# A change to a kernel

A Trainium2 kernel in raw Bass. Each change is traced through the code before it is run; then its result is given, and at the end why.

## The inputs

From the reference program:

~~~python
D_MODEL = 1024
BATCH = 1
SEQ = 256
DEPTH = 2
CTX_LEN = 256
GRID_W = 64
GLA_HEADS = 4
GLA_DK = 64
GLA_DV = 128
GLA_KW = GLA_HEADS * GLA_DK
GLA_VW = GLA_HEADS * GLA_DV
DECAY_RANK = 16
GATE_NORMALIZER = 16.0
CHUNK = 64
CONV_CH = D_MODEL - GLA_VW
CONV_K = 3
MIX_W = GLA_VW + CONV_CH
PROJ_SIZES = (GLA_KW, GLA_KW, GLA_VW, GLA_VW, DECAY_RANK, DECAY_RANK, CONV_CH, CONV_CH, CONV_CH)
PROJ_W = sum(PROJ_SIZES)
D_FF = 2816
N_EXPERTS = 8
TOP_K = 2
D_FF_EXPERT = 3584
N_DENSE = (DEPTH + 1) // 2
N_MOE = DEPTH // 2
EPS = 1e-6
kernel_name = "hybrid_gla_shortconv_moe_dit"
_drawn_inputs = setup_inputs
def setup_inputs(seed: int = 0) -> dict:
    key = jax.random.key(seed)
    ks = iter(jax.random.split(key, 32))
    nrm = lambda shape, scale: jax.random.normal(next(ks), shape, jnp.float32) * scale
    gain = lambda shape: 1.0 + nrm(shape, 0.02)
    d = D_MODEL
    return {
        "x": nrm((BATCH, SEQ, d), 1.0),
        "c": nrm((BATCH, d), 1.0),
        "ctx": nrm((BATCH, CTX_LEN, d), 1.0),
        "c_ctx": nrm((d,), 1.0),
        "w_mod": nrm((DEPTH, d, 6 * d), d ** -0.5),
        "b_mod": nrm((DEPTH, 6 * d), 0.02),
        "g_mix_pre": gain((DEPTH, d)),
        "g_mix_post": gain((DEPTH, d)),
        "w_in": nrm((DEPTH, d, PROJ_W), d ** -0.5),
        "w_decay": nrm((DEPTH, 2, DECAY_RANK, GLA_KW), DECAY_RANK ** -0.5),
        "b_decay": nrm((DEPTH, 2, GLA_KW), 0.5),
        "gla_norm": gain((DEPTH, GLA_DV)),
        "conv_w": nrm((DEPTH, CONV_K, CONV_CH), CONV_K ** -0.5),
        "w_out": nrm((DEPTH, MIX_W, d), MIX_W ** -0.5),
        "g_ffn_pre": gain((DEPTH, d)),
        "g_ffn_post": gain((DEPTH, d)),
        "w1": nrm((N_DENSE, d, D_FF), d ** -0.5),
        "w3": nrm((N_DENSE, d, D_FF), d ** -0.5),
        "w2": nrm((N_DENSE, D_FF, d), D_FF ** -0.5),
        "w_router": nrm((N_MOE, d, N_EXPERTS), d ** -0.5),
        "e_w1": nrm((N_MOE, N_EXPERTS, d, D_FF_EXPERT), d ** -0.5),
        "e_w3": nrm((N_MOE, N_EXPERTS, d, D_FF_EXPERT), d ** -0.5),
        "e_w2": nrm((N_MOE, N_EXPERTS, D_FF_EXPERT, d), D_FF_EXPERT ** -0.5),
    }
def setup_inputs(seed=0):
    import zlib
    import numpy as np
    out = dict(_drawn_inputs(seed))
    spreads = {}
    factors = {'gla_norm': 4.047}
    for name, (base, spread) in spreads.items():
        noise = np.random.default_rng([zlib.crc32(name.encode()), seed]).standard_normal(out[name].shape)
        drawn = base * np.exp(spread * noise) if base else spread * noise
        out[name] = __import__('jax').numpy.asarray(drawn.astype(out[name].dtype))
    for name, factor in factors.items():
        out[name] = (out[name] * factor).astype(out[name].dtype)
    return out
~~~

## The kernel

This version passes the check below. Parts that the changes do not touch are left out, as marked.

~~~python
# ... lines 1 to 5 stand in the diff
F32 = mybir.dt.float32
BF16 = mybir.dt.bfloat16
F32R = mybir.dt.float32r
I32 = mybir.dt.int32
# ... lines 10 to 15 stand in the diff
D = 1024
KD = D // P
CTX, SEQ = 256, 256
TOK = CTX + SEQ
TT = SEQ // P
DEPTH = 2
HEADS, DK, DV = 4, 64, 128
# ... lines 23 to 35 left out
COL = {"qk": 0, "v": 512, "g": 1024, "a": 1536, "B": 1568, "C": 2080, "h": 2592}
BM, GMP, GMO, GFP, GFO, BD, GN, CW, CC, CX = 0, 48, 56, 64, 72, 80, 84, 85, 97, 105
VROWS = 113
MODS = {"start": ((0, 0), (0, 1), (0, 2), (0, 3)), "keys": ((0, 4), (0, 5)), "added": ((0, 6), (0, 7)),
# ... lines 40 to 42 left out
SLOTS = 4
# ... lines 44 to 46 left out
ROWS_AT = HIGH_AT + 3 * KD * P
RINGW = ROWS_AT + 1024
UNITS = 2 * JF
PAIRS = KD // 2
IN_UNITS = []
# ... lines 52 to 162 left out
def plan():
    uses = []
    turn = [0]
    def use(name, bank, *chunks):
        uses.append((name, bank, chunks))
    def rot():
        turn[0] += 1
        return (turn[0] - 1) % 4
    def mods(place, banks=None):
        at = [0]
        def nxt():
            at[0] += 1
            return rot() if banks is None else banks[(at[0] - 1) % len(banks)]
        chunks = MODS[place]
        for n, ch in enumerate(chunks):
            use(("mrow", *ch), nxt(), ("mod", *ch))
            if n:
                use(("mcol", *chunks[n - 1]), nxt())
        use(("mcol", *chunks[-1]), nxt())
# ... lines 182 to 195 stand in the diff
            use(("ssq", 2 * L), 4)
            mods("entry1", (6, 7))
        for m in range(RT):
            use(("q", L, m), rot(), ("qk", L))
        for m in range(RT):
            use(("k", L, m), rot(), ("qk", L))
        use(("a", L), rot(), ("a", L))
        for i in range(4):
            use(("z", L, i), rot())
        if L == 0:
            use(("vec", 1), 7)
        for g in range(NG):
            use(("v", L, g), rot(), ("v", L))
        for b in blocks:
            use(("P", L, 0, b), 4 + b)
        for s in range(len(LEVELS)):
            if s < 2:
                use(("g", L, 2 * s), rot(), ("g", L))
                use(("g", L, 2 * s + 1), rot(), ("g", L))
            else:
                for w in "ChB":
                    use((w, L, s - 2), rot(), (w, L))
            for b in blocks:
                use(("P", L, s + 1, b), 4 + b)
        mods("keys1" if L else "keys", (turn[0] % 4, (turn[0] + 1) % 4))
        for i in range(4):
            use(("kt", L, i), 4 + i)
# ... lines 223 to 245 left out
        use(("ssq", 2 * L + 1), 5)
        if L == 0:
            mods("entry", (6, 7))
            for j in range(JF):
                use(("ffg", j), rot(), ("ff", j // 2))
                use(("ffu", j), rot(), ("ff", j // 2))
            for half in range(2):
                for m in range(4):
                    use(("y2", 4 * half + m), 4 + m if half == 0 else rot(), *[("w2", half, i) for i in range(3)])
            use(("yss", 1), 4)
            mods("second", (5, 6, 7))
    for i in range(2):
        use(("gate", i), (4, 7)[i])
    use(("lg",), 6)
    for i in range(4):
        use(("ht", i), rot())
    use(("pos",), 7)
    for i in range(4):
        use(("out", i), (0, 1, 4, 5)[i])
    return uses
def hybrid_backbone(nc, x, c, ctx_in, c_ctx, w_mod, b_mod, g_mix_pre, g_mix_post, w_in, w_decay, b_decay, gla_norm,
# ... lines 267 to 269 left out
    chunk_order, chunk_last = [], {}
    count = [0] * 8
    for n, (name, bank, chunks) in enumerate(uses):
        tile_at[name], bank_of[name], nth_of[name] = n, bank, count[bank]
        count[bank] += 1
        for ch in chunks:
# ... lines 276 to 281 stand in the diff
    chunk_order.insert(chunk_order.index(("mod", *MODS["residual"][0])), ("ff", 0))
    for half in range(2):
        for i in range(2):
            chunk_last["w2", half, i] = tile_at["y2", 4 * half] - 3 + i
    slot_sum = [0] * SLOTS
    chunk_value, slot_of, chunk_before = {}, {}, {}
    last_chunk = [None] * SLOTS
# ... lines 289 to 295 stand in the diff
        def sb(name, shape, dt=F32):
            return stack.enter_context(nc.sbuf_tensor(name, shape, dt))
        def sem(name):
            return stack.enter_context(nc.semaphore(name))
# ... lines 300 to 304 left out
        xT = sb("xT", [P, KD, TOK])
# ... lines 306 to 318 left out
        vecs = sb("vecs", [P, DEPTH, VROWS])
        modv = sb("modv", [P, DEPTH, 6, KD, 2])
# ... lines 321 to 343 left out
        mrow = ring[:, ROWS_AT:ROWS_AT + 512]
# ... lines 345 to 377 left out
        before = part(6400, P)
# ... lines 379 to 392 left out
        vrow = part(13824, DEPTH, P)
# ... lines 394 to 404 left out
        def slot(name, of=ring):
            i = slot_of[name]
            return of[:, i * CHUNKW:(i + 1) * CHUNKW]
        tile_ready = sem("tile_ready")
        mod_order = [name[1:] for name, _, _ in uses if name[0] == "mrow"]
# ... lines 410 to 415 stand in the diff
        vrow_clear = sem("vrow_clear")
        iota_done = sem("iota_done")
        consts_done = sem("consts_done")
        csil_ready = sem("csil_ready")
# ... lines 420 to 423 left out
        mod_ready = sem("mod_ready")
# ... lines 425 to 509 left out
        def wait_tile(eng, name):
            eng.wait_ge(tile_ready, tile_at[name] + 1)
        def wait_drained(eng, name):
            eng.wait_ge(drained[bank_of[name]], nth_of[name] + 1)
        def drains(ins, name):
            ins.then_inc(drained[bank_of[name]], 1)
        def bank(name):
            return ps[bank_of[name]]
# ... lines 518 to 525 left out
        def in_chunk(u):
            kind, L, i = IN_UNITS[u]
            return ("wo", L, i // 4) if kind == "y" else (kind, L)
        def in_words(u, of=ring):
            kind, L, i = IN_UNITS[u]
# ... lines 531 to 538 left out
        def wait_used(eng, u):
            kind, L, i = IN_UNITS[u]
# ... lines 541 to 546 left out
            else:
                wait_tile(eng, (kind, L, i))
# ... lines 549 to 592 left out
        def rows(w, a, n):
            return w[:, a:a + n].rearrange("(k p) n -> p k n", p=P)
# ... lines 595 to 603 left out
        def _(sp):
            for t in range(NG):
                src = ctx_in[0] if t < 2 else x[0]
                sp.dma_start(xrow[:, t, :], src[(t % 2) * P:(t % 2 + 1) * P, :]).then_inc(rows_in, 16)
            for ch in chunk_order:
                before_ = chunk_before[ch]
                if before_ is not None and before_[0] == "w2" and before_[2] < 2:
                    sp.wait_ge(w2_used, before_[1] * (JF - 1) + 8 * (before_[2] + 1))
                elif before_ is not None:
                    sp.wait_ge(tile_ready, chunk_last[before_] + 1)
                kind = ch[0]
# ... lines 615 to 621 stand in the diff
                elif kind in COL:
                    sp.dma_start(d3, rows(w_in[ch[1]], COL[kind], 512)).then_inc(full, 16)
                elif kind == "wo":
                    sp.dma_start(d3, rows(w_out[ch[1]], 512 * ch[2], 512)).then_inc(full, 16)
                elif kind == "ff":
                    d4 = dst.rearrange("p (w k n) -> p w k n", w=2, k=KD)
                    sp.dma_start(d4[:, 0], rows(w1[0], 256 * ch[1], 256)).then_inc(full, 16)
                    sp.dma_start(d4[:, 1], rows(w3[0], 256 * ch[1], 256)).then_inc(full, 16)
                else:
                    k0 = 8 * ch[2]
                    nk = min(8, JF - k0)
                    src = rows(w2[0][k0 * P:(k0 + nk) * P], 512 * ch[1], 512)
                    sp.dma_start(d3[:, 0:nk], src).then_inc(full, 16)
            for e in range(NE):
                expert = slice(0, 1)
                if e:
                    sp.wait_ge(order_ready, 1)
                    expert = bass.ds(sp.value_load(queue_i[0:1, 1, e:e + 1], min_val=0, max_val=NE - 1), 1)
                for key in ORDER:
                    s, turn_ = piece(e, key)
                    if turn_ == 0 and s < 2 * SLOTS:
                        sp.wait_ge(tile_ready, chunk_last[last_chunk[s // 2]] + 1)
                    elif turn_ == 0:
                        wait_tile(sp, ("mcol", 1, 11) if s == ESLOTS - 3 else ("y", 1, KD - 1))
                    else:
                        wait_free(sp, e * PER + PLACE[key] - ESLOTS)
                    dst = piece_words(e, key)
                    kind, n, i = key
                    if kind == "gu":
# ... lines 651 to 654 left out
                        sp.dma_start(dst.rearrange("p (k n) -> p k n", k=tiles), src).then_inc(piece_in[s], 16)
                    else:
                        r0 = n * BLK + i * 2 * P
                        src = e_w2[0, expert, r0:r0 + 2 * P, :].rearrange("e (p k) n -> p (e k n)", k=2)
                        sp.dma_start(dst, src).then_inc(piece_in[s], 16)
            for i in range(4):
                wait_drained(sp, ("out", i))
                sp.dma_start(out[0, (i // 2) * P:(i // 2 + 1) * P, (i % 2) * 512:(i % 2 + 1) * 512],
                             osb[:, i // 2, (i % 2) * 512:(i % 2 + 1) * 512]).then_inc(stored, 16)
            sp.wait_ge(stored, 64)
        @block.gpsimd
        def _(pool):
# ... lines 667 to 671 left out
            wait_drained(pool, ("y", DEPTH - 1, 0))
# ... lines 673 to 677 left out
        def _(pe):
            at = [0]
            def begin(name, ahead=0):
                assert tile_at[name] == at[0] + ahead, name
                if nth_of[name]:
                    pe.wait_ge(drained[bank_of[name]], nth_of[name])
                return bank(name)
# ... lines 685 to 687 left out
            def weights(ch, **dims):
                pe.wait_ge(chunk_in[slot_of[ch]], chunk_value[ch])
# ... lines 690 to 694 left out
            def add_square(name, k, tiles, n):
                if k == 0 and nth_of[name]:
                    pe.wait_ge(drained[bank_of[name]], nth_of[name])
                pe.wait_ge(sq_ready, nsq[0] + 1)
                ins = pe.matmul(bank(name)[:, 0:n], ones[:], sq[:, nsq[0] % 2, 0:n],
                                start=(k == 0), stop=(k == tiles - 1))
                if k < tiles - 1:
                    ins.then_inc(sq_used, 1)
                else:
                    assert tile_at[name] == at[0], name
                    end(ins)
                nsq[0] += 1
            def last_square(name, n):
                acc = begin(name)
                pe.wait_ge(sq_used, squares_used[name] + KD - 1)
                pe.matmul(acc[:, 0:n], ones[:], tmp[:, 0, 0:n], start=True, stop=False)
                nsq[0] += KD
                pe.wait_ge(sq_ready, nsq[0])
                end(pe.matmul(acc[:, 0:n], ones[:], sq[:, (nsq[0] - 1) % 2, 0:n], start=False, stop=True))
# ... lines 714 to 723 left out
            def mod_rows(layer, i):
                acc = begin(("mrow", layer, i))
                w = weights(("mod", layer, i))
                for kk in range(2):
                    for g in range(4):
                        k = 4 * kk + g
                        ins = pe.matmul(acc[32 * g:32 * g + 32, :], csil[:, k, :], w[:, k, :],
                                        start=(kk == 0), stop=(kk == 1), skip_group_check=True)
                end(ins)
            def mod_cols(layer, i):
                acc = begin(("mcol", layer, i))
                wait_drained(pe, ("mrow", layer, i))
                for m in range(4):
                    ins = pe.transpose(acc[:, m * P:(m + 1) * P], mrow[:, m * P:(m + 1) * P], ident[:])
                end(ins)
# ... lines 739 to 749 left out
            def project_in(name, unit, c0):
                acc = begin(name)
                high, low = in_unit(unit)
# ... lines 753 to 771 left out
            def vectors(L):
                pe.wait_ge(consts_in[L], 16 * 10)
                acc = begin(("vec", L))
# ... lines 775 to 777 left out
            pe.wait_ge(rows_in, 16 * NG)
            for k in range(KD):
                acc = begin(("xt", k))
                for t in range(NG):
# ... lines 782 to 795 stand in the diff
                n = TOK - c0
                groups = range(c0 // P, NG)
                if L:
# ... lines 799 to 806 stand in the diff
                              low[:, k % 2, i * P:(i + 1) * P]) for i, job in enumerate(jobs)]
                    ins = row_products(2 * L * KD + k, tiles, in_high[:, k, :], x_low[:, k, :], k == 0, k == KD - 1)
                    if k % 2 and k < KD - 1:
                        ins.then_inc(pair_used, 1)
                acc = begin(("a", L))
# ... lines 812 to 821 left out
                pe.wait_ge(wdec_in, 16 * 4 * DEPTH)
                for i in range(4):
                    acc = begin(("z", L, i))
# ... lines 825 to 828 left out
                accs = []
                for k in range(KD):
                    if k % 2 == 0:
                        high, low = in_unit(("v", L, k // 2))
                    for g in range(NG):
                        if k == 0:
                            accs.append(begin(("v", L, g), g))
# ... lines 836 to 842 left out
                def scores(s, key, query):
                    for pair in range(c0 // (2 * P), 2):
                        accs = [begin(("P", L, s, 2 * pair + odd), odd) for odd in range(2)]
# ... lines 846 to 898 left out
                for pairs in ((0,), (1,)) if L == 0 else ((0, 1),):
                    heads = [2 * r + p for r in pairs for p in range(2)]
                    accs = {h: begin(("o", L, h), 2 * L + i) for i, h in enumerate(heads)}
# ... lines 902 to 938 left out
                accs = []
# ... lines 940 to 949 left out
                if L == 0:
                    mods("entry")
                    first = range(3)
                    accs = [begin(unit_tile(u), u) for u in first]
# ... lines 954 to 965 left out
                    for half in range(2):
                        accs = []
# ... lines 968 to 1318 left out
        def _(act):
# ... lines 1320 to 1339 left out
            def step(ins):
                steps[0] += 1
                ins.then_inc(astep, 1)
                return steps[0]
            def square(src, n):
                i = n_sq[0]
                if i >= 2:
                    act.wait_ge(*sq_free[i - 2])
                act.activation(sq[:, i % 2, 0:n], src, ACT.Square).then_inc(sq_ready, 1)
                n_sq[0] += 1
            def inverse_rms(name, n, width):
                wait_tile(act, name)
                i = n_rs[0]
                if i >= 2:
                    act.wait_ge(*rs_free[i - 2])
                r = rs[:, i % 2, 0:n]
                drains(act.activation(r, bank(name)[:, 0:n], ACT.Ln, scale=1.0 / width, bias=eps[:]), name)
                wait_drained(act, name)
# ... lines 1358 to 1370 stand in the diff
                            ins = act.activation(high[:, k, cols], hT[:, k, cols], ACT.Identity,
                                                 scale=scale[:, k, w:w + 1], bias=shift[:, k, w:w + 1])
                        ins.then_inc(high_row, 1)
                    for w, cols in halves:
                        ins = act.activation(hT[:, k, cols], hT[:, k, cols], ACT.Identity,
                                             scale=scale[:, k, w:w + 1], bias=shift[:, k, w:w + 1])
                    ins.then_inc(h_ready, 1)
            def output_high(m):
                u = IN_AT_UNIT["y", 1, m]
                ch = in_chunk(u)
                act.wait_ge(chunk_in[slot_of[ch]], chunk_value[ch])
                wait_used(act, u - 3)
                act.copy(in_high_words(u), in_words(u)).then_inc(y1_high, 1)
            def gated(name, m, layer, s, c0):
                gate = modv[:, layer, s, m]
                src = bank(name)
                if c0 == 0:
                    act.activation(hT[:, m, 0:CTX], src[:, 0:CTX], ACT.Identity, scale=gate[:, 0:1])
                drains(act.activation(hT[:, m, CTX:], src[:, CTX - c0:TOK - c0], ACT.Identity, scale=gate[:, 1:2]), name)
# ... lines 1390 to 1419 stand in the diff
                v = vecs[:, L, :]
                if L:
                    for k in range(KD):
                        act.wait_ge(res_ready, (2 * L - 1) * KD + k + 1)
                        square(xT[:, k, :], TOK)
                    inverse_rms(("ssq", 2 * L), TOK, D)
                    take_rows(*MODS["entry1"])
                modulate(2 * L, L, 0, 0, in_high)
                if L == 0:
                    for layer in range(DEPTH):
                        load_decay(layer)
                    load_vectors(1)
                for m in range(RT):
                    wait_tile(act, ("q", L, m))
                    drains(act.mul(qT[:, m, c0:], bank(("q", L, m))[:, 0:n], DK ** -0.5), ("q", L, m))
                for m in range(RT):
                    wait_tile(act, ("k", L, m))
                    drains(act.copy(kT[:, m, :], bank(("k", L, m))[:]), ("k", L, m))
                for i in range(4):
                    wait_tile(act, ("z", L, i))
                    drains(act.activation(la[:, i // 2, i % 2, :], bank(("z", L, i))[:], ACT.Identity,
                                          bias=v[:, BD + i:BD + i + 1]), ("z", L, i))
# ... lines 1442 to 1450 left out
                act.activation(lvl[:, 0], lvl[:, 0], ACT.Ln, bias=one[:]).then_inc(lnz_ready, 1)
                for g in range(NG):
                    wait_tile(act, ("v", L, g))
                    drains(act.copy(vtok[:, g, :], bank(("v", L, g))[:]), ("v", L, g))
                for s in range(len(LEVELS)):
# ... lines 1456 to 1459 left out
                    if s < 2:
                        for m in (2 * s, 2 * s + 1):
                            wait_tile(act, ("g", L, m))
                            drains(act.copy(mixT[:, m, c0:], bank(("g", L, m))[:, 0:n]), ("g", L, m))
                    else:
# ... lines 1465 to 1467 left out
                        drains(act.copy(tmp[:, 0, 0:n], bank(("C", L, s - 2))[:, 0:n]), ("C", L, s - 2))
# ... lines 1469 to 1471 left out
                wait_tile(act, ("P", L, len(LEVELS), 3))
# ... lines 1473 to 1480 left out
                for i in range(4):
                    wait_tile(act, ("kt", L, i))
                    g0 = 2 * (i % 2)
                    drains(act.copy(kdt[:, i // 2, g0:g0 + 2, :],
# ... lines 1485 to 1523 left out
                if L == 0:
                    for j in range(JF):
# ... lines 1526 to 1528 left out
                        drains(act.activation(tmp[:, j % 2, :], bank(("ffg", j))[:], ACT.Silu), ("ffg", j))
# ... lines 1530 to 1539 left out
            for i in range(2):
                wait_tile(act, ("gate", i))
                drains(act.copy(gate_rows[:, 4 * i:4 * i + 4, :],
# ... lines 1543 to 1545 left out
            for i in range(4):
                wait_tile(act, ("ht", i))
                drains(act.copy(htok[:, i // 2, (i % 2) * 512:(i % 2 + 1) * 512], bank(("ht", i))[:]), ("ht", i))
            act.wait_ge(route_ready, 1)
            def take_gather(e, to):
                act.wait_ge(gather_ready, 2 * e + 2)
                act.copy(to[:, 4:8, :], ps[5][:].rearrange("p (m t) -> p m t", m=4)).then_inc(xsel_scalar, 1)
            def few(e):
# ... lines 1554 to 1556 left out
                for blocks in SPANS:
# ... lines 1558 to 1564 left out
                    for b in blocks:
                        act.wait_ge(turn_ready, e * STEPS + 2 * b + 2)
                        act.copy(eh[:, b % 2, 0:256], ps[6 + b % 2][:, 0:256]).then_inc(eh_ready, 2)
            def few_end(e):
                act.wait_ge(y_ready, STEPS * (e + 1))
                act.copy(yslot[0:FEW, 0:512], ps[0][0:FEW, :]).then_inc(y_scalar, STEPS)
            def mid(e):
                narrow_next = act.mark_branch_hint_location()
                def split(n):
                    if n < PER:
# ... lines 1575 to 1579 left out
                        act.copy(highs[at_ % HIGHS], piece_words(e, ORDER[n])).then_inc(high_ready, 1)
# ... lines 1581 to 1587 left out
                def turned(b):
                    act.wait_ge(turn_ready, e * STEPS + 2 * b + 2)
                    act.copy(eh_high[:, b % 2, :], ps[6 + b % 2][:]).then_inc(eh_ready, 2)
# ... lines 1591 to 1602 left out
                act.copy(yslot[:, 0:512], ps[0][:]).then_inc(y_scalar, STEPS)
                return narrow_next
            def big(e):
                act.sem_inc(high_ready, PER)
                take_gather(e, xsel)
                for blocks in SPANS:
# ... lines 1609 to 1614 left out
                    for t in range(2):
                        for b in blocks:
                            act.wait_ge(turn_ready, e * STEPS + big_step(b, t) + 1)
                            act.copy(big_eh[:, 2 * t + b % 2, :], ps[6 + b % 2][:]).then_inc(eh_ready, 1)
# ... lines 1619 to 1621 left out
            def rest():
# ... lines 1623 to 1628 left out
                act.activation(token_sums[:, 4:6], token_sums[:, 4:6], ACT.Ln, scale=1.0 / D,
                               bias=eps[:]).then_inc(token_ln, 1)
# ... lines 1631 to 1634 left out
        def _(dve):
            steps = [0]
            n_rs = [0]
            def step(ins):
                steps[0] += 1
                ins.then_inc(vstep, 1)
                return steps[0]
            def wait_step(n=None):
                dve.wait_ge(vstep, steps[0] if n is None else n)
# ... lines 1644 to 1653 left out
            for s, half in enumerate(LEVELS):
# ... lines 1655 to 1661 left out
            step(dve.tensor_scalar(band, iota_r, -0.5, None, ALU.is_gt))
            for edge in range(RANK, P, RANK):
                wait_step()
                step(dve.scalar_tensor_tensor(out=band, in0=iota_r, scalar=edge - 0.5, in1=band, op0=ALU.is_gt,
                                              op1=ALU.subtract))
# ... lines 1667 to 1675 stand in the diff
                return dve.tensor_tensor(dst, src, high, ALU.subtract)
            def split_unit(u):
                ch = ("ff", u // 4)
                dve.wait_ge(chunk_in[slot_of[ch]], chunk_value[ch])
                if 3 <= u < 6:
                    wait_tile(dve, ("y", 0, KD - 1))
                elif u >= 6:
# ... lines 1683 to 1686 left out
            def split_step(d):
                half, k = d // JF, d % JF
                ch = ("w2", half, k // 8)
                w = slot(ch).rearrange("p (k n) -> p k n", k=KD)[:, k % 8, :]
                w_low = slot(ch, ring_r).rearrange("p (k n) -> p k n", k=KD)[:, k % 8, :]
                if d in (2, 3):
                    wait_tile(dve, unit_tile(UNITS - 1))
                dve.wait_ge(chunk_in[slot_of[ch]], chunk_value[ch])
# ... lines 1695 to 1699 left out
                dve.wait_ge(vstep, steps[0] - 1)
                low_part(ff_low[d % 4], ffh[:, k, :], ff_high[d % 4].bitcast(F32)).then_inc(w2_split, 1)
                wait_step()
                low_part(w_low, w, w2_high[d % 4].bitcast(F32)).then_inc(w2_split, 1)
            def split_in(*units):
# ... lines 1705 to 1711 stand in the diff
                    wait_step()
                    low_part(in_words(u, ring_r), in_words(u), in_high_words(u).bitcast(F32)).then_inc(in_split, 1)
            def output_low(*tiles):
                for m in tiles:
# ... lines 1716 to 1722 left out
            def low_row(norm, k, low, high):
                dve.wait_ge(h_ready, KD * norm + k + 1)
                low_part(low[:, k, :], hT[:, k, :], high[:, k, :].bitcast(F32)).then_inc(x_split, 1)
            def divide(dst, src, r):
                dve.tensor_tensor(dst, src, r, ALU.mult).then_inc(scaled, 1)
# ... lines 1728 to 1731 left out
            def normalise(norm, c0, split=None, between=()):
                r = inverse(TOK - c0)
                for k in range(KD):
                    divide(hT[:, k, c0:], xT[:, k, c0:], r)
                    if split and k >= 2:
                        low_row(norm, k - 2, *split)
                    if k == 5:
                        split_in(*between)
# ... lines 1740 to 1742 left out
            def add_branch(post, names, c0):
# ... lines 1744 to 1748 left out
                for k in range(KD):
# ... lines 1750 to 1752 left out
                    dve.tensor_tensor(xT[:, k, c0:], xT[:, k, c0:], hT[:, k, c0:], ALU.add).then_inc(res_ready, 1)
            def add_one_square(name, k, n):
                acc = tmp[:, 0, 0:n]
                i = first_square[name] + k
                dve.wait_ge(sq_ready, i + 1)
                if k == 0:
                    ins = dve.tensor_copy(acc, sq[:, i % 2, 0:n])
                else:
                    dve.wait_ge(sq_used, squares_used[name] + k)
                    ins = dve.tensor_tensor(acc, acc, sq[:, i % 2, 0:n], ALU.add)
                ins.then_inc(sq_used, 1)
            def add_squares(name, n, between):
                for k in range(KD - 1):
                    add_one_square(name, k, n)
                    between(k)
            def take_mods(*chunks):
                for layer, i in chunks:
                    name = ("mcol", layer, i)
                    s, k0 = i // 2, 4 * (i % 2)
                    wait_drained(dve, ("vec", layer))
                    wait_tile(dve, name)
                    part_ = bank(name)[:].rearrange("p (m g j) -> p m j g", m=4, g=4)[:, :, 0:2, :]
                    dst = modv[:, layer, s, k0:k0 + 4, :]
                    drains(dve.tensor_reduce(dst, part_, AX_X, ALU.add), name)
                    wait_drained(dve, name)
                    bias = vecs[:, layer, BM + 4 * i:BM + 4 * i + 4].unsqueeze(2).broadcast_to([P, 4, 2])
                    gain = {1: GMP, 2: GMO, 4: GFP, 5: GFO}.get(s)
                    ins = dve.tensor_tensor(dst, dst, bias, ALU.add)
                    if gain is None:
                        ins.then_inc(mod_ready, 1)
                    else:
                        step(ins)
                        wait_step()
                        g = vecs[:, layer, gain + k0:gain + k0 + 4].unsqueeze(2).broadcast_to([P, 4, 2])
# ... lines 1787 to 1805 stand in the diff
                n = TOK - c0
                v = vecs[:, L, :]
                if L:
                    normalise(2 * L, 0, (x_low, in_high), (("qk", 1, 3),))
                    split_in(("v", 1, 0), ("v", 1, 1))
                    take_mods(*MODS["entry1"])
                wait_tile(dve, ("a", L))
                acc = bank(("a", L))
                step(dve.tensor_scalar(a2[:, 0, :], acc[:], rank_rows[:, 0:1], None, ALU.mult))
                drains(dve.tensor_scalar(a2[:, 1, :], acc[:], rank_rows[:, 1:2], None, ALU.mult), ("a", L))
                wait_step()
                split_in(("v", L, 2), ("v", L, 3))
# ... lines 1818 to 1823 left out
                for r in range(RT):
                    step(dve.tensor_tensor_scan(cum[:, 0, r, :], first0[:], la[:, 0, r, :], 0.0, ALU.mult, ALU.add))
                    step(dve.tensor_tensor_scan(cum[:, 1, r, ::-1], last0[:, ::-1], la[:, 1, r, ::-1], 0.0,
                                                ALU.mult, ALU.add))
# ... lines 1828 to 1838 left out
                        wait_tile(dve, ("P", L, s - 1, 3))
# ... lines 1840 to 1844 left out
                def take_scores(s):
                    for b in range(c0 // P, 4):
# ... lines 1847 to 1849 left out
                        if s == 0:
                            same = ident[:].unsqueeze(1).broadcast_to([P, 4, P])
                            drains(dve.scalar_tensor_tensor(out=att[:, b], in0=acc, scalar=2.0, in1=same,
                                                            op0=ALU.mult, op1=ALU.mult), name)
                        else:
                            wait_drained(dve, ("P", L, s - 1, b))
                            mask = masks[:, s - 1, :].unsqueeze(1).broadcast_to([P, 4, P])
                            drains(dve.copy_predicated(att[:, b], mask, acc), name)
                def conv(i):
# ... lines 1859 to 1862 left out
                    drains(dve.tensor_tensor(u, tmp[:, 0, 0:n], bank(dve_h)[:, 0:n], ALU.mult), dve_h)
                    wait_drained(dve, dve_h)
                    y = mixT[:, HEADS + i, c0:]
                    dve.tensor_scalar(y, u, v[:, CW + 4 + i:CW + 5 + i], None, ALU.mult).then_inc(conv_read, 1)
# ... lines 1867 to 1882 left out
                    drains(dve.tensor_tensor(y, y, bank(dve_b)[:, 0:n], ALU.mult), dve_b)
# ... lines 1884 to 1889 left out
                for s in range(len(LEVELS)):
# ... lines 1891 to 1894 left out
                    for side, t in ((0, qT), (1, kT)):
                        dve.wait_ge(decay_ready, 2 * (len(LEVELS) * L + s) + side + 1)
                        buf = lvl[:, s % 2, side, :, c0:]
                        dve.tensor_tensor(buf, buf, t[:, :, c0:], ALU.mult).then_inc(level_ready, 1)
# ... lines 1899 to 1902 left out
                wait_tile(dve, ("P", L, len(LEVELS) - 1, 3))
# ... lines 1904 to 1908 left out
                for d in range(2):
                    dve.wait_ge(state_exp, 6 * L + d + 1)
                    dve.tensor_tensor(lvl[:, 0, d], lvl[:, 0, d], kT, ALU.mult).then_inc(state_ops, 1)
                take_scores(len(LEVELS))
                for d in range(2):
                    dve.wait_ge(state_exp, 6 * L + d + 3)
                    dve.tensor_tensor(lvl[:, 1, d, :, c0:], lvl[:, 1, d, :, c0:], qT[:, :, c0:],
                                      ALU.mult).then_inc(state_ops, 1)
# ... lines 1917 to 1921 left out
                for d in range(2):
                    order = list(range(NCH)) if d == 0 else list(range(3, -1, -1)) + list(range(NCH - 1, 3, -1))
                    seen = set()
                    for at_, ch in enumerate(order):
# ... lines 1926 to 1933 left out
                        for r in range(RT):
                            add = acc[:, (2 * j + r) * DV:(2 * j + r + 1) * DV]
# ... lines 1936 to 1946 left out
                            if closes and r == RT - 1:
                                drains(ins, name)
# ... lines 1949 to 1958 left out
                def head(h):
# ... lines 1960 to 1964 left out
                    drains(dve.tensor_tensor(t, r, bank(name)[:, 0:n], ALU.mult), name)
                    wait_drained(dve, name)
                    dve.wait_ge(gate_ready, HEADS * L + h + 1)
                    dve.scalar_tensor_tensor(out=mixT[:, h, c0:], in0=t, scalar=v[:, GN:GN + 1], in1=mixT[:, h, c0:],
                                             op0=ALU.mult, op1=ALU.mult).then_inc(mix_ready, 1)
# ... lines 1970 to 1976 left out
                if L == 0:
                    split_in(("y", L, 0), ("y", L, 1))
                head(2)
                if L == 0:
                    split_in(("y", L, 2))
                head(3)
                if L == 0:
                    take_mods(*MODS["outputs"])
                def units_between(k):
                    if k + 3 < KD:
                        if L:
                            output_low(k + 3)
                        else:
                            split_in(("y", L, k + 3))
                    if L == 0 and k == KD - 3:
                        for u in range(3):
                            split_unit(u)
                add_squares(("yss", 2 * L), n, units_between)
                add_branch(2 * L, lambda k: ("y", L, k), c0)
                take_mods(*MODS["residual" if L == 0 else "last"])
                if L:
                    dve.wait_ge(mod_ready, 12 * DEPTH)
                    for k in range(KD):
                        ins = dve.tensor_scalar(gate_diag[:, k, :], ident[:], modv[:, 1, 5, k, 1:2], None, ALU.mult)
                    ins.then_inc(gate_diag_ready, 1)
                normalise(2 * L + 1, c0, None if L else (x_low, x_high))
                if L == 0:
                    take_mods(*MODS["entry"])
                    for j in range(JF):
# ... lines 2006 to 2013 left out
                        drains(dve.tensor_tensor(ffh[:, j, :], tmp[:, j % 2, :], bank(("ffu", j))[:], ALU.mult),
                               ("ffu", j))
                    for d in range(2, 2 * JF):
                        split_step(d)
                        if d in range(JF + 5, JF + 13, 2):
                            add_one_square(("yss", 1), (d - JF - 5) // 2, TOK)
                    wait_step_used(dve, 2 * JF - 3)
                    split_in(("qk", 1, 0), ("qk", 1, 1), ("qk", 1, 2))
                    add_branch(1, lambda k: ("y2", k), 0)
                    take_mods(*MODS["second"])
# ... lines 2024 to 2030 left out
            drains(dve.tensor_copy(lg, bank(("lg",))[:, 0:TT * NE].rearrange("p (t e) -> p t e", t=TT)), ("lg",))
# ... lines 2032 to 2070 left out
            drains(dve.tensor_copy(cnt_i[:], acc[:, 2 * NE:3 * NE]), ("pos",))
# ... lines 2072 to 2077 left out
            def select(e):
                if e >= 2:
                    dve.wait_ge(sum_done, 4 * (e - 1))
                for t in range(TT):
# ... lines 2082 to 2085 left out
                    dve.tensor_scalar(selw[:, e % 2, t, :], slotno, one_hot, part_of,
                                      ALU.is_equal, ALU.mult).then_inc(sel_ready, 1)
# ... lines 2088 to 2136 left out
            def add_slots(e, banks=NEAR_SUMS):
                for i, (t, half) in enumerate(SUMS):
# ... lines 2139 to 2141 left out
                    dve.tensor_tensor(y, y, acc[:], ALU.add).then_inc(sum_done, 1)
            def few(e):
# ... lines 2144 to 2150 left out
                for b in range(NB):
# ... lines 2152 to 2154 left out
                    for q in range(2):
                        cols = slice(q * 256, (q + 1) * 256)
                        dve.tensor_tensor(hid[H * q:H * q + H, b % 2, 0:256], esg[H:2 * H, b % 2, cols],
                                          narrow_bank(b)[H:2 * H, cols], ALU.mult).then_inc(hid_ready, 1)
# ... lines 2159 to 2168 left out
            def mid(e):
# ... lines 2170 to 2177 left out
                def gate(b):
# ... lines 2179 to 2182 left out
                    dve.tensor_tensor(hid[:, b % 2, :], esg[:, b % 2, :], up_bank(b)[:],
                                      ALU.mult).then_inc(hid_ready, 2)
# ... lines 2185 to 2210 left out
            def big(e):
# ... lines 2212 to 2220 left out
                def add(s):
# ... lines 2222 to 2235 left out
                for s, blocks in enumerate(SPANS):
                    for t in range(2):
                        for b in blocks:
# ... lines 2239 to 2242 left out
                            dve.tensor_tensor(big_hid[:, 2 * t + b % 2, :], esg[:, b % 2, :], up[:],
                                              ALU.mult).then_inc(hid_ready, 1)
# ... lines 2245 to 2257 left out
            def rest():
                def gate_row(i):
                    cols = slice((i % 2) * 512, (i % 2 + 1) * 512)
                    dve.wait_ge(sum_done, 4 * (NE - 1) + SUMS.index((i // 2, i % 2)) + 1)
                    dve.tensor_tensor(osb[:, i // 2, cols].rearrange("p (k n) -> p k n", k=4),
                                      yacc[:, i // 2, cols].rearrange("p (k n) -> p k n", k=4),
                                      gate_rows[:, 4 * (i % 2):4 * (i % 2) + 4, :], ALU.mult).then_inc(y_gated, 1)
# ... lines 2265 to 2268 left out
                dve.tensor_reduce(token_sums[:, 4:6], sums_, AX_X, ALU.add).then_inc(token_sum_ready, 1)
# ... lines 2270 to 2272 left out
                for i in range(4):
# ... lines 2274 to 2276 left out
                    drains(dve.scalar_tensor_tensor(out=osb[:, i // 2, cols], in0=osb[:, i // 2, cols],
# ... lines 2278 to 2296 left out
~~~

## The check

Each version is built for the chip and then run in the instruction-level simulator with its race detector on. The run must end, and the outputs must be finite and agree with the reference within bounds. A version can fail by a data race, a semaphore race, a deadlock, NaN or inf, wrong values, a read of memory that it has not written, or a refusal by the build. The simulator fills memory that was never written with NaN and refuses most reads of bytes that still belong to an earlier tile. The race detector takes semaphore waits and drains, with what follows from them, as order. Queue order serves between TensorE's matmuls and transposes, except in the row-tile case below; on another engine it does not order a compute instruction's write after an earlier compute instruction's read, whatever the distance. It also counts as data races, when nothing orders them, two engines on one PSUM bank and 32-partition quadrant, reads included; two matmuls from different row tiles of one tiling mode into one bank and quadrant; and two Pool instructions in which different Q7 cores both read or both write the same 16 partitions, the cores being counted from each operand's start partition. A wait on an engine's compute instruction covers its earlier compute instructions. Most reads of SBUF or PSUM bytes last written under another tensor's name are refused, padding included.

## Change 1, to the kernel above

~~~diff
--- before.py
+++ after.py
@@ -1,5 +1,4 @@
 from contextlib import ExitStack
-from itertools import islice
 import numpy as np
 import concourse.bass as bass
 from concourse import mybir
@@ -10,6 +9,7 @@
 U8 = mybir.dt.uint8
 ALU = mybir.AluOpType
 ACT = mybir.ActivationFunctionType
+SILU = "silu_and_others"
 LOG_AND_EXP = "natural_log_exp_and_others"
 AX_X = mybir.AxisListType.X
 P = 128
@@ -182,14 +182,11 @@
     use(("vec", 0), 6)
     for k in range(KD):
         use(("xt", k), rot())
-    start = MODS["start"]
-    for n, ch in enumerate(start):
-        use(("mrow", *ch), rot(), ("mod", *ch))
-        if n:
-            use(("mcol", *start[n - 1]), rot())
-        if n == 2:
+    for q, ch in enumerate(MODS["start"]):
+        use(("mrow", *ch), 5, ("mod", *ch))
+        use(("mcol", *ch), 6 + q % 2)
+        if q == 0:
             use(("ssq", 0), 4)
-    use(("mcol", *start[-1]), rot())
     for L in range(DEPTH):
         blocks = range(4) if L == 0 else range(2, 4)
         if L:
@@ -276,6 +273,8 @@
             if ch not in chunk_last:
                 chunk_order.append(ch)
             chunk_last[ch] = n
+    chunk_order.remove(("qk", 0))
+    chunk_order.insert(1, ("qk", 0))
     chunk_order.remove(("ff", 0))
     chunk_order.remove(("qk", 1))
     chunk_order.insert(chunk_order.index(("mod", *MODS["second"][0])), ("qk", 1))
@@ -289,7 +288,7 @@
     for ch in chunk_order:
         i = min(range(SLOTS), key=lambda s: -1 if last_chunk[s] is None else chunk_last[last_chunk[s]])
         slot_of[ch], chunk_before[ch], last_chunk[i] = i, last_chunk[i], ch
-        slot_sum[i] += 32 if ch[0] == "ff" else 16
+        slot_sum[i] += 32 if ch[0] == "ff" or ch[1:] in MODS["start"] else 16
         chunk_value[ch] = slot_sum[i]
     sums = [(name, 1 if name[0] == "oss" else KD) for name, _, _ in uses if name[0] in ("ssq", "oss", "yss")]
     with ExitStack() as stack:
@@ -410,6 +409,7 @@
         drained = [sem(f"bank{i}_drained") for i in range(8)]
         chunk_in = [sem(f"chunk_in{i}") for i in range(SLOTS)]
         rows_in = sem("rows_in")
+        pair_in = [sem(f"pair_in{p}") for p in range(PAIRS - 1)]
         consts_in = [sem(f"consts_in{i}") for i in range(DEPTH)]
         router_in = sem("router_in")
         wdec_in = sem("wdec_in")
@@ -615,7 +615,17 @@
                 dst = slot(ch)
                 full = chunk_in[slot_of[ch]]
                 d3 = dst.rearrange("p (k n) -> p k n", k=KD)
-                if kind == "mod":
+                if ch == ("qk", 0):
+                    continue
+                elif kind == "mod" and ch[1:] in MODS["start"]:
+                    p = ch[2]
+                    for half in range(2):
+                        sp.dma_start(d3[:, :, 256 * half:256 * (half + 1)],
+                                     rows(w_mod[0], D * half + 256 * p, 256)).then_inc(full, 16)
+                    qk = slot(("qk", 0)).rearrange("p (k n) -> p k n", k=KD)[:, 2 * p:2 * p + 2]
+                    qk_in = pair_in[p] if p < PAIRS - 1 else chunk_in[slot_of["qk", 0]]
+                    sp.dma_start(qk, rows(w_in[0][2 * p * P:(2 * p + 2) * P], COL["qk"], 512)).then_inc(qk_in, 16)
+                elif kind == "mod":
                     sp.dma_start(d3, rows(w_mod[ch[1]], 512 * ch[2], 512)).then_inc(full, 16)
                 elif kind == "a":
                     sp.dma_start(d3[:, :, 0:2 * RANK], rows(w_in[ch[1]], COL["a"], 2 * RANK)).then_inc(full, 16)
@@ -782,14 +792,9 @@
                     ins = pe.transpose(acc[:, t * P:(t + 1) * P], xrow[:, t, k * P:(k + 1) * P], ident[:])
                 end(ins)
             pe.wait_ge(csil_ready, 2)
-            start = MODS["start"]
-            for n, ch in enumerate(start):
-                mod_rows(*ch)
-                if n:
-                    mod_cols(*start[n - 1])
-                for k in range(3 * n, min(3 * n + 3, KD)):
-                    add_square(("ssq", 0), k, KD, TOK)
-            mod_cols(*start[-1])
+            mod_rows(*MODS["start"][0])
+            mod_cols(*MODS["start"][0])
+            last_square(("ssq", 0), TOK)
             pe.wait_ge(router_in, 16)
             for L in range(DEPTH):
                 c0 = first_col(L)
@@ -799,8 +804,15 @@
                     square_sum(("ssq", 2 * L), KD, TOK)
                     mods("entry1")
                 jobs = [("q", L, m, c0) for m in range(RT)] + [("k", L, m, 0) for m in range(RT)]
-                accs = [begin(job[0:3], i) for i, job in enumerate(jobs)]
+                late = MODS["start"][1:] if L == 0 else ()
+                if late:
+                    mod_rows(*late[0])
+                accs = [begin(job[0:3], i + (2 * len(late) - 1 if late else 0)) for i, job in enumerate(jobs)]
                 for k in range(KD):
+                    if late and k in (1, 3, 5):
+                        mod_cols(*late[k // 2])
+                    elif late and k in (2, 4):
+                        mod_rows(*late[k // 2])
                     if k % 2 == 0:
                         high, low = in_unit(("qk", L, k // 2))
                     tiles = [(accs[i][:, 0:TOK - job[3]], job[3], high[:, k % 2, i * P:(i + 1) * P],
@@ -1358,13 +1370,17 @@
                 act.activation(r, r, ACT.Exp, scale=-0.5).then_inc(rs_ready, 1)
                 n_rs[0] += 1
             def wait_mods(layer, s):
-                act.wait_ge(mod_ready, 12 * layer + 2 * s + 2)
+                act.wait_ge(mod_ready, len(MODS["start"]) + 12 * layer + 2 * s + 2)
             def modulate(norm, layer, s, c0, high=None):
                 scale, shift = modv[:, layer, s + 1], modv[:, layer, s]
                 halves = [(1, slice(CTX, TOK))] if c0 else [(0, slice(0, CTX)), (1, slice(CTX, TOK))]
                 for k in range(KD):
-                    if k in (0, 4):
-                        act.wait_ge(mod_ready, 12 * layer + 2 * s + 3 + k // 4)
+                    if norm == 0 and k % 2 == 0:
+                        if k:
+                            take_rows(MODS["start"][k // 2])
+                        act.wait_ge(mod_ready, k + 2)
+                    elif norm and k in (0, 4):
+                        act.wait_ge(mod_ready, len(MODS["start"]) + 12 * layer + 2 * s + 3 + k // 4)
                     act.wait_ge(scaled, 2 * KD * norm + k + 1)
                     if high is not None:
                         for w, cols in halves:
@@ -1390,30 +1406,27 @@
             def take_vectors(L):
                 wait_tile(act, ("vec", L))
                 drains(act.copy(vecs[:, L, :], bank(("vec", L))[:, 0:VROWS]), ("vec", L))
+            act.preload_act_table_set(SILU)
             take_vectors(0)
             wait_drained(act, ("vec", 0))
             act.wait_ge(consts_done, 1)
             act.activation(csil[:, :, 0], vecs[:, 0, CC:CC + 8], ACT.Silu).then_inc(csil_ready, 1)
             act.activation(csil[:, :, 1], vecs[:, 0, CX:CX + 8], ACT.Silu).then_inc(csil_ready, 1)
-            act.preload_act_table_set(LOG_AND_EXP)
             def take_rows(*chunks):
                 for layer, i in chunks:
                     wait_tile(act, ("mrow", layer, i))
                     if (layer, i) != (0, 0):
                         wait_tile(act, ("mcol", *mod_order[mod_order.index((layer, i)) - 1]))
                     drains(act.copy(mrow, bank(("mrow", layer, i))[:]), ("mrow", layer, i))
-            start_squares = iter(range(KD))
-            def start_square(n):
-                for k in islice(start_squares, n):
-                    wait_drained(act, ("xt", k))
-                    square(xT[:, k, :], TOK)
-            start_square(2)
-            for n, ch in enumerate(MODS["start"]):
-                take_rows(ch)
-                if n < 2:
-                    start_square(3)
-                elif n == 2:
-                    inverse_rms(("ssq", 0), TOK, D)
+            for k in range(KD):
+                if k % 2 == 0:
+                    wait_tile(act, ("xt", k + 1))
+                    drains(act.copy(xT[:, k + 1, :], bank(("xt", k + 1))[:]), ("xt", k + 1))
+                wait_drained(act, ("xt", k))
+                square(xT[:, k, :], TOK)
+            take_rows(MODS["start"][0])
+            act.preload_act_table_set(LOG_AND_EXP)
+            inverse_rms(("ssq", 0), TOK, D)
             for L in range(DEPTH):
                 c0 = first_col(L)
                 n = TOK - c0
@@ -1667,9 +1680,6 @@
             wait_step()
             step(dve.tensor_scalar(rank_rows[:, 0:1], band, -1.0, None, ALU.mult))
             step(dve.tensor_scalar(band, band, 1.0, None, ALU.add))
-            for k in range(KD):
-                wait_tile(dve, ("xt", k))
-                drains(dve.tensor_copy(xT[:, k, :], bank(("xt", k))[:]), ("xt", k))
             def high_part(dst, src):
                 return dve.tensor_copy(dst, src)
             def low_part(dst, src, high):
@@ -1705,7 +1715,10 @@
                 for unit in units:
                     u = IN_AT_UNIT[unit]
                     ch = in_chunk(u)
-                    dve.wait_ge(chunk_in[slot_of[ch]], chunk_value[ch])
+                    if unit[0:2] == ("qk", 0) and unit[2] < PAIRS - 1:
+                        dve.wait_ge(pair_in[unit[2]], 16)
+                    else:
+                        dve.wait_ge(chunk_in[slot_of[ch]], chunk_value[ch])
                     if u >= 3:
                         wait_used(dve, u - 3)
                     step(high_part(in_high_words(u), in_words(u)))
@@ -1787,19 +1800,46 @@
                         add = 1.0 if s in (1, 4) else 0.0
                         dve.scalar_tensor_tensor(out=dst, in0=dst, scalar=add, in1=g, op0=ALU.add,
                                                  op1=ALU.mult).then_inc(mod_ready, 1)
+            def take_pair(p):
+                name = ("mcol", 0, p)
+                wait_drained(dve, ("vec", 0))
+                wait_tile(dve, name)
+                part_ = bank(name)[:].rearrange("p (m g j) -> p m j g", m=4, g=4)[:, :, 0:2, :]
+                dst = [modv[:, 0, s, 2 * p:2 * p + 2, :] for s in range(2)]
+                step(dve.tensor_reduce(dst[1], part_[:, 2:4], AX_X, ALU.add))
+                drains(dve.tensor_reduce(dst[0], part_[:, 0:2], AX_X, ALU.add), name)
+                bias = [vecs[:, 0, BM + KD * s + 2 * p:BM + KD * s + 2 * p + 2].unsqueeze(2).broadcast_to([P, 2, 2])
+                        for s in range(2)]
+                wait_step()
+                step(dve.tensor_tensor(dst[1], dst[1], bias[1], ALU.add))
+                wait_drained(dve, name)
+                dve.tensor_tensor(dst[0], dst[0], bias[0], ALU.add).then_inc(mod_ready, 1)
+                wait_step()
+                g = vecs[:, 0, GMP + 2 * p:GMP + 2 * p + 2].unsqueeze(2).broadcast_to([P, 2, 2])
+                dve.scalar_tensor_tensor(out=dst[1], in0=dst[1], scalar=1.0, in1=g, op0=ALU.add,
+                                         op1=ALU.mult).then_inc(mod_ready, 1)
+            for k in range(0, KD, 2):
+                wait_tile(dve, ("xt", k))
+                drains(dve.tensor_copy(xT[:, k, :], bank(("xt", k))[:]), ("xt", k))
+                if k:
+                    add_one_square(("ssq", 0), k // 2 - 1, TOK)
+            for k in range(KD // 2 - 1, KD - 1):
+                add_one_square(("ssq", 0), k, TOK)
+            split_in(("qk", 0, 0))
+            take_pair(0)
             for k in range(KD):
                 wait_drained(dve, ("xt", k))
-            take_mods(*MODS["start"][0:2])
             r = inverse(TOK)
             for k in range(3):
                 divide(hT[:, k, :], xT[:, k, :], r)
-            take_mods(*MODS["start"][2:4])
             for p in range(PAIRS):
-                split_in(("qk", 0, p))
                 for k in (2 * p, 2 * p + 1):
                     low_row(0, k, x_low, in_high)
                     if k + 3 < KD:
                         divide(hT[:, k + 3, :], xT[:, k + 3, :], r)
+                if p < PAIRS - 1:
+                    take_pair(p + 1)
+                    split_in(("qk", 0, p + 1))
             split_in(("v", 0, 0), ("v", 0, 1))
             for L in range(DEPTH):
                 c0 = first_col(L)
~~~

### Trace

1. Hunks in order.
- The `islice` import goes and `SILU` is added.
- `plan()`: start `mrow` tiles move to bank 5, `mcol` to banks 6 and 7, and `("ssq", 0)` stays on bank 4 after the first `mcol`.
- `chunk_order`: `("qk", 0)` moves to index 1.
- `slot_sum`: a second condition now gives 32.
- New semaphores `pair_in[0..2]`.
- SP: start mods load in two DMAs, with a two-row-tile piece of qk after each.
- PE: one start mod first, `last_square`, and the other three mods inside the q/k loop.
- ACT: `wait_mods` and `modulate` thresholds; odd `xt` tiles are drained here; table preloads move.
- DVE: `xt` copies move, `split_in` waits on `pair_in`, and `take_pair` replaces `take_mods` at the start.

2. Plan against PE order. The plan gives mrow0, mcol0, ssq, mrow1, mcol1, mrow2, mcol2, mrow3, mcol3, q. PE issues mrow0, mcol0, `last_square`, mrow1, then begins q/k with `i + (2 * len(late) - 1)`, which is ahead by 5. Exactly five tiles remain: mcol1, mrow2, mcol2, mrow3, mcol3. In the loop k=1 does mcol1, k=2 mrow2, k=3 mcol2, k=4 mrow3, k=5 mcol3. The assertion `tile_at[name] == at[0] + ahead` holds.

3. Slots at the start. The order is mod0, qk0, mod1, mod2, mod3. The first four take slots 0, 1, 2, 3. mod3 takes the slot whose last chunk is used earliest, slot 0, with mod0 before it. SP waits for mrow0's tile, which PE produces without needing mod3. The qk pieces 0 to 2 raise `pair_in[p]` by 16. Piece 3 raises `chunk_in[1]` by 16, and `chunk_value` for qk0 is 16. These agree.

4. Can the interleaving of ACT, DVE and PE block?
- DVE does `split_in(qk,0,0)` and `take_pair(0)`, which raises `mod_ready` to 2.
- ACT at k=0 waits for `k + 2` = 2 and passes. It makes rows 0 and 1.
- DVE's `low_row` 0 and 1 follow, and divides for k=3 and k=4 are issued.
- PE runs k=0, then mcol1, which needs ACT's drain of mrow1. ACT takes that at k=2, after mrow1 was issued.
- DVE's `take_pair(1)` raises the count to 4; ACT at k=2 waits for 4.
- The last trip, k=6, waits for 8, and `take_pair(3)` supplies it.
No cycle appears here.

5. Square path. ACT makes eight squares, DVE folds seven through `add_one_square` into `tmp[:, 0]`, and PE's `last_square` adds the eighth. The old `add_square` raised `sq_used` seven times and the new path also does seven. The tables `first_square`, `squares_used` and `sq_free` are filled in lines left out, so nothing is claimed of them.

6. PSUM at the start. `take_pair` reads bank 6 or 7 after `wait_tile`. It drains on its second `tensor_reduce`, the later of the two reads. DVE reads even `xt` tiles and ACT odd ones, on different rotating banks. PE's `begin` waits on `drained` before reusing a bank. The two adds and the `scalar_tensor_tensor` in `take_pair` each follow a `wait_step` or `wait_drained`.

7. `chunk_value` arithmetic: `slot_sum[i] += 32 if ch[0] == "ff" or ch[1:] in MODS["start"] else 16`. Which other chunks satisfy the second condition? `MODS["start"]` is `((0, 0), (0, 1), (0, 2), (0, 3))`. The test carries no check that `ch[0] == "mod"`.
- `("qk", 0)[1:]` is `(0,)`: not in the set.
- `("mod", 0, 4)[1:]` is `(0, 4)`: not in the set.
- `("wo", L, i // 4)` from `in_chunk` gives `("wo", 0, 0)` and `("wo", 0, 1)`, whose tails `(0, 0)` and `(0, 1)` are in the set.
- `("w2", half, i)` with half 0 and i = 0, 1, 2 gives `(0, 0)`, `(0, 1)`, `(0, 2)`, also in the set.

8. What does SP actually add for these? Its split branch is guarded by `kind == "mod" and ch[1:] in MODS["start"]`, so wo goes to `elif kind == "wo":` with one DMA and `.then_inc(full, 16)`. w2 likewise adds 16. Thus `chunk_value["wo", 0, 0]` is 16 above what its slot's semaphore holds once that chunk has landed.

9. Can a later chunk in the slot supply the missing 16? The wait is in `split_in`: `dve.wait_ge(chunk_in[slot_of[ch]], chunk_value[ch])`, reached through `split_in(("y", L, 0), ("y", L, 1))` at L=0. The next chunk in that slot makes SP wait on `tile_ready` for `chunk_last[before_] + 1`, a tile that uses wo. PE cannot produce that y tile until DVE has split the weights. So DVE waits for SP, SP for PE, and PE for DVE. The other adders to the semaphore are earlier chunks of the slot, already counted at their true values, and expert pieces use `piece_in`. The cycle closes: a deadlock in layer 0, independent of timing.

10. A further place: the start now raises `mod_ready` eight times instead of four, so the total is 28. `wait_mods` and `modulate` gain `len(MODS["start"])`. The line `dve.wait_ge(mod_ready, 12 * DEPTH)` before `gate_diag` keeps 24. It would pass with the last four increments outstanding, among them the `scalar_tensor_tensor` writing `modv[:, 1, 5]` for chunk (1, 11). The Trainium skill states on its VectorE page that the drain does not make a same-engine read after write safe, so this is a data race. It lies in layer 1, after the point where the run has stopped.

11. Weighing. The missing 16 on `wo` is certain on every schedule and is met in layer 0 at the first output-projection split. The weakened wait for `gate_diag` comes later and should not be reached. The start-up reordering shows no earlier fault in the printed lines. The forecast is a deadlock.

Verdict before the run: it deadlocks (chance of passing: 3 in 100).

### Result

The version deadlocked.

~~~text
DeadlockException: Deadlock detected!
simulate(): machine quiescent with 9 timeline(s) still parked — deadlock:
  Core 0: PE waits for DVE, DVE waits for SP, SP waits for PE.
  The program has branches, so an instruction said to be still to come may never run.
  Core 0: PE is stuck at I-2953 (EventSemaphore, just before kernel.py:768): in_split (Sem145) is 24 and must be >= 25. DVE I-24143 (TensorTensor, kernel.py:1686) would add 1, but comes 2 instructions after I-24140, where DVE is stuck; 39 more instructions would add to it.
  Core 0: DVE is stuck at I-24140 (EventSemaphore, just before kernel.py:1684): chunk_in1 (Sem110) is 80 and must be >= 96. SP I-109 (DMACopy, kernel.py:629) would add 16, but SP is stuck at it; 11 more instructions would add to it.
  Core 0: SP is stuck at I-109 (DMACopy, kernel.py:629): tile_ready (Sem100) is 114 and must be >= 118. PE I-3021 (Matmult, kernel.py:770) would add 1, but comes 51 instructions after I-2953, where PE is stuck; 174 more instructions would add to it.
  Core 0: PL is stuck at I-1675 (Iota, kernel.py:683): bank2_drained (Sem103) is 15 and must be >= 41. ACT I-20042 (Activation, kernel.py:1405) would add 1, but comes 7 instructions after I-20034, where ACT is stuck; 27 more instructions would add to it.
  Core 0: ACT is stuck at I-20034 (EventSemaphore, just before kernel.py:
~~~

## Trying a fix

Steps 7 to 9 found it: DVE wants `chunk_in1` at 96, finds 80, exactly the uncounted 16. SP's stuck line 629 is the ordinary mod load, behind tile 118; PE lacks split 25. Testing the kind also corrects `w2`. Step 10's `gate_diag` threshold is mended too.

~~~diff
--- before.py
+++ after.py
@@ -289,5 +289,5 @@
         i = min(range(SLOTS), key=lambda s: -1 if last_chunk[s] is None else chunk_last[last_chunk[s]])
         slot_of[ch], chunk_before[ch], last_chunk[i] = i, last_chunk[i], ch
-        slot_sum[i] += 32 if ch[0] == "ff" or ch[1:] in MODS["start"] else 16
+        slot_sum[i] += 32 if ch[0] == "ff" or (ch[0] == "mod" and ch[1:] in MODS["start"]) else 16
         chunk_value[ch] = slot_sum[i]
     sums = [(name, 1 if name[0] == "oss" else KD) for name, _, _ in uses if name[0] in ("ssq", "oss", "yss")]
@@ -2036,5 +2036,5 @@
                 take_mods(*MODS["residual" if L == 0 else "last"])
                 if L:
-                    dve.wait_ge(mod_ready, 12 * DEPTH)
+                    dve.wait_ge(mod_ready, len(MODS["start"]) + 12 * DEPTH)
                     for k in range(KD):
                         ins = dve.tensor_scalar(gate_diag[:, k, :], ident[:], modv[:, 1, 5, k, 1:2], None, ALU.mult)
~~~

Each `chunk_value` now equals what SP adds: 32 for the four start mods and `ff`, 16 for `wo` and `w2`. The wait before `gate_diag` becomes 28, reached as 8 from `take_pair`, 8 from the rest of layer 0 and 12 from layer 1, so it can be met. The remaining risk is a `mod_ready` threshold in a left-out line, or a race later in the run that the deadlock hid. Neither shows in printed lines, so a pass is likely. Chance of passing: 87 in 100.

The patched version passed the check.

The run confirms that both corrected counts together pass; no chip ran it. The patch cures the deadlock by making `chunk_value` equal what SP adds, and gives up no part of the change. The hunk on `mod_ready` was not tested alone. In the cause, "the uncounted 16" is inverted: `slot_sum` counted 16 that SP never added.

## Why change 1 failed

A `wait_ge` must count every increment it relies on, and its threshold must not exceed the increments that can arrive without the waiter going on. The rule is the code's own arithmetic: `chunk_value` is a running sum that the `then_inc` calls of SP's load branches must match. Before the change only `ff` had two DMAs, and its kind was tested. The Trainium skill's DMA page has a completed DMA raise its semaphore by 16, so a chip would hang as well.

The trace in hindsight. The forecast of a deadlock was right. Steps 7 to 9 hold and decided it.

Step 10's second fault is real in count: `take_pair` raises `mod_ready` eight times where four stood, so 24 became 28, and `12 * DEPTH` lagged by four. The patched version waits for `len(MODS["start"]) + 12 * DEPTH`; the race itself was never run. Of those four only the last can be outstanding at that wait, because in `take_mods` each chunk's `wait_drained` covers the writes of the chunk before it; one open write is enough for the race. That (1, 11) is among the last four increments rests on `MODS` lines left out. Step 5 left the square tables open; the patched version's run closes that for the simulator alone.

To carry over. When a change gives some chunks more DMAs and the expected count is chosen by a name test, run that test over every chunk kind and compare each with the `then_inc` total its load branch really issues. When extra increments join a shared counter, recount every wait on it.
